# A change to a kernel

A Trainium2 kernel in raw Bass. Each change is traced through the code before it is run; then its result is given, and at the end why.

## The inputs

From the reference program:

~~~python
D_MODEL = 1024
BATCH = 1
SEQ = 512
DEPTH = 1
D_RWKV = D_MODEL
RWKV_HEAD = 64
RWKV_HEADS = D_RWKV // RWKV_HEAD
LORA_W = 64
LORA_A = 64
LORA_G = 128
DECAY_SCALE = math.exp(-0.5)
GN_EPS = 64e-5
D_CONV = D_MODEL
CONV_WIDTH = 31
N_EXPERTS = 64
TOP_K = 8
N_GROUPS = 8
TOPK_GROUPS = 4
D_EXPERT = 256
D_SHARED = 256
ROUTED_SCALE = 2.5
MOE_BLOCK = 1024
N_BRANCH = 2
LN_EPS = 1e-5
RW_SPLITS = (D_RWKV, D_RWKV, D_RWKV, LORA_W, LORA_W, LORA_A, LORA_A, LORA_G)
RW_COLS = sum(RW_SPLITS)
P_TOTAL = RW_COLS + 2 * D_CONV + N_BRANCH * D_MODEL
kernel_name = "hybrid_rwkv7_conformer_moe_encoder"
_drawn_inputs = setup_inputs
def setup_inputs(seed: int = 0) -> dict:
    key = jax.random.key(seed)
    ks = iter(jax.random.split(key, 48))
    L, D, E, F, Fs = DEPTH, D_MODEL, N_EXPERTS, D_EXPERT, D_SHARED
    beta = (8.0 * DEPTH) ** -0.25
    nrm = lambda shape, s: jax.random.normal(next(ks), shape, jnp.float32) * s
    uni = lambda shape, lo, hi: jax.random.uniform(next(ks), shape, jnp.float32, lo, hi)
    gain = lambda shape: 1.0 + nrm(shape, 0.05)
    return {
        "x": nrm((BATCH, SEQ, D), 1.0),
        "c": nrm((BATCH, D), 1.0),
        "ada_w": nrm((L, D, 6 * D), 0.5 * D ** -0.5),
        "ada_b": nrm((L, 6 * D), 0.02),
        "w_in": nrm((L, D, P_TOTAL), D ** -0.5),
        "shift_mu": uni((L, 2, RW_COLS), 0.0, 0.5),
        "w0": uni((L, 2, D_RWKV), -5.0, 1.0),
        "w_up": nrm((L, 2, LORA_W, D_RWKV), 0.1),
        "a0": nrm((L, 2, D_RWKV), 0.2),
        "a_up": nrm((L, 2, LORA_A, D_RWKV), 0.5 * LORA_A ** -0.5),
        "g_up": nrm((L, LORA_G, D_RWKV), LORA_G ** -0.5),
        "k_k": 0.85 + nrm((L, D_RWKV), 0.05),
        "k_a": gain((L, D_RWKV)),
        "r_k": nrm((L, RWKV_HEADS, RWKV_HEAD), 0.1),
        "lnx_w": gain((L, D_RWKV)),
        "lnx_b": nrm((L, D_RWKV), 0.02),
        "conv_w": nrm((L, CONV_WIDTH, D_CONV), CONV_WIDTH ** -0.5),
        "conv_b": nrm((L, D_CONV), 0.02),
        "cnorm_w": gain((L, D_CONV)),
        "cnorm_b": nrm((L, D_CONV), 0.02),
        "cpw_w": nrm((L, D_CONV, D), beta * D_CONV ** -0.5),
        "cpw_b": nrm((L, D), 0.02),
        "gate_b": nrm((L, N_BRANCH, D), 0.1),
        "w_o": nrm((L, D, D), beta * D ** -0.5),
        "ln1_w": gain((L, D)),
        "ln1_b": nrm((L, D), 0.02),
        "router_w": nrm((L, D, E), D ** -0.5),
        "router_b": nrm((L, E), 0.01),
        "exp_gate": nrm((L, E, D, F), D ** -0.5),
        "exp_up": nrm((L, E, D, F), D ** -0.5),
        "exp_down": nrm((L, E, F, D), beta * F ** -0.5),
        "sh_gate": nrm((L, D, Fs), D ** -0.5),
        "sh_up": nrm((L, D, Fs), D ** -0.5),
        "sh_down": nrm((L, Fs, D), beta * Fs ** -0.5),
        "ln2_w": gain((L, D)),
        "ln2_b": nrm((L, D), 0.02),
    }
def setup_inputs(seed=0):
    import zlib
    import numpy as np
    out = dict(_drawn_inputs(seed))
    spreads = {}
    factors = {'lnx_b': 2.804, 'conv_b': 2.867, 'cnorm_b': 3.016, 'ln2_b': 2.943, 'cnorm_w': 2.823}
    for name, (base, spread) in spreads.items():
        noise = np.random.default_rng([zlib.crc32(name.encode()), seed]).standard_normal(out[name].shape)
        drawn = base * np.exp(spread * noise) if base else spread * noise
        out[name] = __import__('jax').numpy.asarray(drawn.astype(out[name].dtype))
    for name, factor in factors.items():
        out[name] = (out[name] * factor).astype(out[name].dtype)
    return out
~~~

## The kernel

This version passes the check below. Parts that the changes do not touch are left out, as marked.

~~~python
from contextlib import ExitStack
import math
import concourse.bass as bass
from concourse import mybir
F32 = mybir.dt.float32
I32 = mybir.dt.int32
F32R = mybir.dt.float32r
ALU = mybir.AluOpType
ACT = mybir.ActivationFunctionType
AX_X = mybir.AxisListType.X
P = 128
T = 512
D = 1024
KC = D // P
TT = T // P
# ... lines 16 to 26 left out
    def __init__(self, eng, sem, held=None):
        self.eng, self.sem, self.n, self.trip, self.held = eng, sem, 0, 0, held
# ... lines 29 to 51 left out
    def sb(self, name, shape, dt=F32):
        return self.ctx.enter_context(self.nc.sbuf_tensor(f"{self.stage}_{name}", list(shape), dt))
    def ps(self, name, shape=(P, 512)):
        return self.ctx.enter_context(self.nc.psum_tensor(f"{self.stage}_{name}", list(shape), F32))
    def sem(self, name):
        self.sems.append(self.nc.alloc_semaphore(f"{self.stage}_{name}"))
        return self.sems[-1]
HD = 64
C = 64
# ... lines 61 to 65 left out
    def keep(ap, base, pattern, mult, op=ALU.is_ge):
        ch(nc.gpsimd.affine_select(out=ap, in_=ap, compare_op=op, fill=0.0, base=base, pattern=pattern,
                                   channel_multiplier=mult))
# ... lines 69 to 108 left out
def modulation_and_norm(nc, g, x, c, ada_w, ada_b, shift_mu, conv_w, conv_b, cnorm_w, cnorm_b, cpw_b, gate_b,
                        w0, a0, k_k, k_a, r_k, lnx_w, lnx_b, w_in):
    with ExitStack() as ctx:
# ... lines 112 to 128 left out
        mv = s.sb("mv", [P, TT, 2])
        std = s.sb("std", [P, TT])
        rstd = s.sb("rstd", [P, TT])
        acc = [s.ps(f"acc{i}") for i in range(2)]
# ... lines 133 to 140 left out
        silu_done, mod_done, var_done, std_done, xn_done, tp_done, tp_used, dve, masks = (s.sem(n) for n in (
# ... lines 142 to 159 left out
        def _(act):
# ... lines 161 to 163 left out
            def split(vec):
                return vec.rearrange("(k p) -> k p", p=P)
# ... lines 166 to 240 left out
        def _(v):
# ... lines 242 to 280 left out
            def u_of(h):
                cs = slice(4 * h, 4 * h + 4)
# ... lines 283 to 312 left out
RAW, SPLIT, BANKS_P, N_ST = 5, 4, 5, 4
# ... lines 314 to 320 left out
def tap_plan():
    work = {"ha": 0.7, "r": 1.7, "k": 1.7, "v": 1.7, "lora": 1.7}
    quota, ends, credit, done = [], [], 0.0, 0
# ... lines 324 to 334 left out
def projections_and_conv(nc, g, ada_w, ada_b, w_in, cpw_w, w_up, a_up):
    with ExitStack() as ctx:
# ... lines 337 to 366 left out
        stored = [s.sem(f"stored{i}") for i in range(N_ST)]
# ... lines 368 to 371 left out
        S = {n: s.sem(n) for n in names}
# ... lines 373 to 436 left out
        def _(pool):
# ... lines 438 to 440 left out
            def decay_and_rate(d):
                pool.wait_ge(S["th"], 2 * d + 2)
                ch(nc.gpsimd.tensor_scalar(tw[d], tw[d], -DS / 2, -DS / 2, ALU.mult, ALU.add))
                pool.sem_inc(S["logw"], 1)
                ch.mark(nc.gpsimd.tensor_scalar(kd0[:, d], ta[d], par[:, 0, 5:6], par[:, 0, 6:7], ALU.mult, ALU.add))
                ch(nc.gpsimd.tensor_scalar(ta[d], ta[d], 0.5, 0.5, ALU.mult, ALU.add))
                ch(nc.gpsimd.tensor_tensor(kd0[:, d], kd0[:, d], inb0[:, 1], ALU.mult))
                if d == 1:
                    ch(nc.gpsimd.tensor_tensor(sq0, inb0[:, 0], kd0[:, 0], ALU.mult))
                    ch.mark(nc.gpsimd.tensor_scalar(sq0, sq0, par[:, 0, 7:8], None, ALU.mult))
                pool.wait_ge(S["scanned"], d + 1)
                nc.gpsimd.tensor_tensor(tw[d], Ls[d], tw[d], ALU.subtract).then_inc(S["edone"], 1)
                if d == 0:
                    pool.wait_ge(S["kk_rn"], 1)
                    pool.wait_ge(S["kk_done"], 1)
                    ch(nc.gpsimd.tensor_tensor(kk0, kk0, nrm, ALU.mult))
                ch(nc.gpsimd.tensor_tensor(ta[d], ta[d], kk0, ALU.mult))
# ... lines 458 to 643 left out
        def _(v):
# ... lines 645 to 687 left out
            def centre():
                v.wait_ge(S["mean_done"], 1)
                for k in range(KC):
                    nc.vector.tensor_tensor(hc[:, k], hc[:, k], pstat[:], ALU.subtract).then_inc(S["cent"], 1)
# ... lines 692 to 696 left out
            def scan(d):
                v.wait_ge(S["logw"], d + 1)
                r = slice(None) if d == 0 else slice(None, None, -1)
                nc.vector.tensor_tensor_scan(Ls[d][:, r], g["cmask"][:], tw[d][:, r], 0.0, ALU.mult, ALU.add).then_inc(S["scanned"], 1)
# ... lines 701 to 739 left out
def constants(nc, g):
    with ExitStack() as ctx:
        s = Scope(nc, ctx, "const")
        ms, done = s.sem("ms"), s.sem("done")
        block = ctx.enter_context(nc.Block())
        @block.gpsimd
        def _(pool):
            nc.gpsimd.memset(g["ident"][:], 0.0).then_inc(ms, 1)
            nc.gpsimd.memset(g["cz"][:], 0.0).then_inc(done, 1)
            nc.gpsimd.memset(g["sel"][:, 0:7], 0.0).then_inc(done, 1)
            nc.gpsimd.memset(g["sel"][:, 7:8], 1.0).then_inc(done, 1)
            nc.gpsimd.memset(g["sel"][:, 8:15], 0.0).then_inc(done, 1)
            nc.gpsimd.memset(g["mean1024"][:], 1.0 / D).then_inc(done, 1)
            nc.gpsimd.memset(g["eps"][:, 0:1], LN_EPS).then_inc(done, 1)
            nc.gpsimd.memset(g["eps"][:, 1:2], 64e-5).then_inc(done, 1)
            pool.wait_ge(ms, 1)
            nc.gpsimd.affine_select(out=g["ident"][:], in_=g["ident"][:], compare_op=ALU.not_equal, fill=1.0, base=0,
                                    pattern=[[-1, P]], channel_multiplier=1).then_inc(done, 1)
NCH = T // C
# ... lines 759 to 762 left out
HALF_C = C // 2
# ... lines 764 to 766 left out
RAS = 3
BL = 16
NB = C // BL
HEADS = [slice(h * HD, (h + 1) * HD) for h in range(2)]
# ... lines 771 to 773 left out
FILL = {0: {"A": (("TQ", 0),), "B": (("Z", 1), ("TV", 0), ("Z", 2)), "C": (("Z", 3), ("MV", 0), ("GB", 2)), "D": (("Z", 4), ("TB", 0)),
            "E": (("Z", 5), ("TK", 0), ("GB", 3), ("ZW", 4)), "F": (("Z", 6), ("GK", 1), ("Z", 7)), "G": (("SS", 2),), "H": (("G", 0),),
            "I": ()},
        1: {"A": (("TQ", 0),), "B": (("Z", 1), ("MEAN", -1), ("Z", 2)), "C": (("Z", 3), ("MV", 0), ("KN", 2)), "D": (("Z", 4), ("TB", 0)),
# ... lines 778 to 784 stand in the diff
            n, k, end = J - 1, k, JOBS
        elif name in BY_PAIR:
# ... lines 787 to 793 left out
class UnitUses:
    def __init__(self):
        self.use, self.of, self.taken = {}, {}, 0
        self.take(FIRST)
        for J in range(JOBS):
# ... lines 799 to 812 left out
def rwkv(nc, g, w_up, a_up, g_up):
    plan = UnitUses()
    uses = plan.use
    with ExitStack() as ctx:
# ... lines 817 to 831 left out
        GC = g["GC"]
        QR = [g[f"QR{i}"] for i in range(3)] + [s.sb("QR3", [P, 2, NCH, C])]
        KB = [g[f"KB{i}"] for i in range(3)] + [s.sb("KB3", [P, 2, NCH, C])]
        RAs = [s.sb(f"RA{i}", [P, NCH, C]) for i in range(RAS)]
# ... lines 836 to 839 left out
        Tts = [land[0], s.sb("Tt1", [P, NCH, C])]
        Tn = s.sb("Tn", [P, NCH, C])
        Us = [[s.sb(f"U{d}{level}", [P, NCH, C]) for level in range(2)] for d in range(2)]
# ... lines 843 to 851 left out
        sbank, ybank, tbank, xbank = (s.ps(n) for n in ("sbank", "ybank", "tbank", "xbank"))
        X = xbank[:, 0:BL * BL].rearrange("p (i j) -> p i j", i=BL)
        full = [s.sem(f"full{i}") for i in range(UNITS)]
        free = [s.sem(f"free{i}") for i in range(UNITS)]
# ... lines 856 to 859 left out
        S = {n: s.sem(n) for n in names}
        in_ready = [s.sem(f"in_ready{i}") for i in range(3)]
        wst_ready, fin_ready = ([s.sem(f"{n}{i}") for i in range(2)] for n in ("wst_ready", "fin_ready"))
# ... lines 863 to 877 left out
        def rows_of(image, d, c):
            return bass.AP(image.tensor, d * IMAGE + c * NB * CORNER, [[C, HD], [PLANE, NCH], [1, C]])
# ... lines 880 to 884 left out
        def _(sp):
            sp.sem_inc(in_ready[0], 48)
            sp.sem_inc(wst_ready[0], 64)
            def load_inputs(p):
                if p >= 3:
                    wait_full(sp, ("TV", 2 * (p - 3), 0))
                    sp.wait_ge(S["bon_done"], p - 2)
# ... lines 892 to 903 stand in the diff
            def load_gate(p):
                if p >= 1:
                    wait_read(sp, ("G", p - 1, 0))
                sp.dma_start(gst[:], g_up[0, :, p * P:(p + 1) * P]).then_inc(S["gst_ready"], 16)
            def load_fin(p):
# ... lines 909 to 911 left out
                sp.dma_start(fin[p % 2][:, 1], g["yb"][p]).then_inc(fin_ready[p % 2], 16)
            def from_gram(s, d):
                if d == 0:
                    sp.wait_ge(S["ra_read"], 2 * s + 1)
                    src = RAs[(2 * s) % RAS]
# ... lines 917 to 921 left out
                for c in range(2):
                    sp.dma_start(rows_of(g["gram"], d, c), src[HEADS[c]]).then_inc(S[f"dumped{d}"], 16)
            def blocks_of(s, d):
# ... lines 925 to 927 left out
                sp.dma_start(XR[HEADS[d]], corners_of(g["gram"], d * HD, HD)).then_inc(S["blocks"], 16)
            def to_images(s):
# ... lines 930 to 935 left out
                sp.dma_start(corners_of(g["solved"], 0, P), XS[:]).then_inc(S["stored"], 16)
                sp.wait_ge(S["stored"], 16 * (s + 1))
                if s >= 1:
                    wait_full(sp, ("AC", 2 * (s - 1), 0))
                for c in range(2):
                    sp.dma_start(land[0][HEADS[c]], rows_of(g["solved"], 0, c)).then_inc(S["landed0"], 16)
                if s >= 1:
                    sp.wait_ge(S["u_full"], 4 * s - 1)
# ... lines 944 to 952 stand in the diff
            sp.wait_ge(S["zeroed"], 4)
            for d in range(2):
                for c in range(2):
                    sp.dma_start(rows_of(g["solved"], d, c), Us[0][0][HEADS[c]]).then_inc(S["cleared"], 16)
# ... lines 957 to 960 left out
            for p in range(PAIRS - 1):
                if p + 2 < PAIRS:
                    load_inputs(p + 2)
# ... lines 964 to 972 left out
        def _(pool):
# ... lines 974 to 976 left out
            def decay_and_rate(q):
                p, d = divmod(q, 2)
                pool.wait_ge(S["th"], q + 1)
# ... lines 980 to 986 stand in the diff
                nc.gpsimd.tensor_tensor(Es[:], Ls[:], lw[:], ALU.subtract).then_inc(S["edone"], 1)
            def bonus_terms(p):
                if p >= 1:
                    wait_read(pool, ("BO", p - 1, 0))
                ch(nc.gpsimd.tensor_tensor(sq[:], inb[p % 3][:, 0], kd[:, 0], ALU.mult))
                nc.gpsimd.tensor_scalar(sq[:], sq[:], par[:, p, 7:8], None, ALU.mult).then_inc(S["rkk"], 1)
            def keys(q):
                p, d = divmod(q, 2)
                kp, Qq, Kq = kk[p % 2], QR[q % QS], KB[q % QS]
                if d == 0:
                    wait_read(pool, ("KN", p, 0))
# ... lines 998 to 1009 left out
                pool.sem_inc(S["bd_ready"], 1)
            def bonus(p):
                wait_read(pool, ("BO", p, 0))
# ... lines 1013 to 1018 left out
            def level_masks():
                for d, (low, high) in enumerate(((mlow, mup), (mup, mlow))):
                    ch.mark(nc.gpsimd.memset(mj[d][:, 1], 0.0))
                    for b in range(2):
                        ch.mark(nc.gpsimd.tensor_scalar(mj[d][:, 0, b], low[:, 4], side[:, b:b + 1], -1.0, ALU.mult, ALU.mult))
                    ch.wait()
                    ch(nc.gpsimd.memset(mj[d][:, 1, d], -1.0))
# ... lines 1026 to 1042 stand in the diff
                if J + 3 < JOBS:
                    decay_and_rate(J + 3)
# ... lines 1045 to 1053 left out
        def _(pe):
# ... lines 1055 to 1064 left out
            def mm(out, lhsT, rhs, start=True, stop=True):
                return nc.tensor.matmul(out, lhsT, rhs, start=start, stop=stop)
# ... lines 1067 to 1096 left out
            def spread(key):
                name, p, _ = key
                pe.wait_ge(S["rn_ready" if name == "KN" else "rd_ready"], p if name == "KN" else p + 1)
# ... lines 1100 to 1104 left out
            def bonus(key):
                pe.wait_ge(S["rkk"], key[1] + 1)
# ... lines 1107 to 1110 left out
            def gram(key):
                name, q, _ = key
                of = 1 if name == "GB" else 0
                pe.wait_ge(S["bd_ready"], q + 1)
                o = begin(key)
                for i, h, c in crossed():
                    hs, n = HEADS[h], 2 * i + c
                    ins = mm(o[HEADS[c], h, i * P:(i + 1) * P], KB[q % QS][hs, of, n], QR[q % QS][hs, 0:2, n])
                end(ins, key)
            def turn(key):
                name, J, _ = key
                p = J // 2
                if name == "TV":
                    pe.wait_ge(in_ready[p % 3], 48 * (p // 3 + 1))
                o = begin(key)
                for i in range(QUAD):
                    ns = slice(2 * i, 2 * i + 2)
                    src = {"TV": inb[p % 3][:, 2, i * P:(i + 1) * P], "TQ": flat(QR[J % QS][:, 0, ns]), "TK": flat(KB[J % QS][:, 0, ns]),
                           "TB": flat(KB[J % QS][:, 1, ns])}[name]
                    ins = nc.tensor.transpose(o[:, 0, i * P:(i + 1) * P], src, g["ident"][:])
                end(ins, key)
            def values(key):
                _, J, _ = key
                wait_read(pe, ("TV", J - J % 2, 0))
                wait_read(pe, ("GK", J, 0))
                o = begin(key)
                for n in range(NCH):
# ... lines 1138 to 1143 stand in the diff
                    pe.wait_ge(S["t5a"], J)
                    pe.wait_ge(S["t5d"], J)
                else:
# ... lines 1147 to 1160 stand in the diff
                pe.wait_ge(S["t5a"], J + 1)
                pe.wait_ge(S["t5d"], J + 1)
# ... lines 1163 to 1165 left out
                for n in range(NCH):
                    at = (n % QUAD) * P
                    for cs in HEADS:
                        ins = mm(o[cs, n // QUAD, at:at + P], Tts[J % 2][cs, n], flat(W[cs, n]))
                end(ins, key)
            def read_out(J):
# ... lines 1172 to 1175 left out
                wait_read(pe, ("GB", J, 0))
# ... lines 1177 to 1181 left out
            def sums(J, at):
# ... lines 1183 to 1185 left out
                for i in range(QUAD):
                    for h in range(2):
                        n, c = QUAD * h + i, 2 * i + of_y
                        cs, ks = slice(c * C, (c + 1) * C), HEADS[of_y]
# ... lines 1190 to 1192 left out
                    for h in range(2):
# ... lines 1194 to 1196 left out
                        cs, ks = slice(c * C, (c + 1) * C), HEADS[of_s]
# ... lines 1198 to 1201 left out
            def state(J, n):
                c = order(J % 2)[n]
                cs = slice(c * C, (c + 1) * C)
# ... lines 1205 to 1257 left out
        def _(act):
# ... lines 1259 to 1296 left out
            def last_level(J):
                act.wait_ge(S["t_full"], 2 * J + 2)
                d = J % 2
                rows, cs = slice(d * HALF_C, (d + 1) * HALF_C), slice((1 - d) * HALF_C, (2 - d) * HALF_C)
# ... lines 1301 to 1303 left out
            def next_state(J, n):
                c = order(J % 2)[n]
                act.wait_ge(S["s_full"], 7 * J + n + 1)
                nc.scalar.activation(Sb[:, (n + 1) % 2], sbank[:, c * C:(c + 1) * C], ACT.Copy,
                                     scale=GC[:, J % 8, c:c + 1]).then_inc(S["s_ready"], 1)
# ... lines 1309 to 1323 left out
            def read(key):
                name, n, _ = key
                if name in ("SS", "VAR"):
                    root(key)
                elif name == "GB":
                    gram_half(key)
                elif name in ("KN", "DV", "GK", "MEAN"):
                    pass
                elif name == "TQ":
                    copied(key, W[:, :, 0].rearrange("p (h i) t -> p h i t", h=2), by_head(wait_full(act, key)))
                elif name == "MV":
                    copied(key, W[:, :, 1], wait_full(act, key)[:, 0].rearrange("p (n t) -> p n t", n=NCH), scale=-1.0)
                elif name == "TB":
                    copied(key, RBs[n % QS][:, :, 1].rearrange("p (h i) t -> p h i t", h=2), by_head(wait_full(act, key)))
                elif name in ("TV", "TK"):
                    copied(key, (Vtm if name == "TV" else Kt)[:].rearrange("p (h i) t -> p h i t", h=2), by_head(wait_full(act, key)))
                elif name == "ZW":
                    tanh_parts(key)
                elif name == "BO":
                    if n >= 3:
                        act.wait_ge(S["merged"], n - 2)
                    copied(key, bon[n % 3][:], wait_full(act, key)[:, 0])
                elif name == "G":
                    if n >= 2:
                        act.wait_ge(S["merged"], n - 1)
                    copied(key, gbuf[n % 2][:], wait_full(act, key)[:, 0])
            for done in ("th", "exps", "exp_before"):
                act.sem_inc(S[done], 2)
            for done in ("kk_done", "kk_sq"):
# ... lines 1353 to 1361 stand in the diff
            for J in range(JOBS):
                p, d = divmod(J, 2)
# ... lines 1364 to 1399 left out
        def _(v):
            ch = Chain(v, S["vchain"])
            v.sem_inc(S["scanned"], 2)
            def norm_inverse(p):
                wait_read(v, ("SS", p, 0))
                ch(nc.vector.tensor_scalar(nrm[:], nrm[:], 1e-12, None, ALU.max))
                nc.vector.reciprocal(rn[:], nrm[:]).then_inc(S["rn_ready"], 1)
# ... lines 1407 to 1412 left out
                now_read(nc.vector.tensor_tensor(kk[p % 2][:], kk[p % 2][:], o[:, 0], ALU.mult), ("KN", p, 0))
            def scan(q):
                v.wait_ge(S["logw"], q + 1)
                v.wait_ge(S["exps"], q)
                r = slice(None) if q % 2 == 0 else slice(None, None, -1)
                nc.vector.tensor_tensor_scan(Ls[:, r], cmask[:], lw[:, r], 0.0, ALU.mult, ALU.add).then_inc(S["scanned"], 1)
            def gram_read(key):
                name, q, _ = key
                d = q % 2
                if name == "GB":
                    v.wait_ge(S["ra_read"], q + 1)
                    o = wait_full(v, key)[:].rearrange("p h (i a t) -> p h i a t", i=QUAD, a=2)
                    ins = nc.vector.tensor_tensor(RBs[q % QS][:, :, 0].rearrange("p (h i) t -> p h i t", h=2), o[:, :, :, 1],
                                                  rep(rep(mg[:, d, 1], QUAD), 2), ALU.mult)
                else:
                    o = wait_full(v, key)
                    ins = nc.vector.tensor_tensor(MKs[d][:].rearrange("p u a t -> p u (a t)"),
                                                  o[:].rearrange("p b (i t) -> p (b i) t", i=QUAD), rep(flat(mg[:, d]), NCH), ALU.mult)
                now_read(ins, key)
# ... lines 1432 to 1435 left out
            def start(J):
                v.wait_ge(S[f"landed{J % 2}"], 32 * (J // 2 + 1))
                if J % 2 == 0:
                    if J > 0:
                        v.wait_ge(S["u_full"], 2 * J)
                    turned(Tn, land[0]).then_inc(S["start_ready"], 1)
                else:
                    if J > 1:
                        wait_full(v, ("AC", J - 2, 0))
                    turned(Tts[1], land[1]).then_inc(S["start_ready"], 1)
# ... lines 1446 to 1448 left out
            def solve(ks):
                for k in ks:
                    shape = [P, k, BL - k]
                    part = tmp[:, 0:k, 0:BL - k]
                    ch(nc.vector.tensor_tensor(part, XR[:, 0:k, k:k + 1].broadcast_to(shape), X[:, k:k + 1, k:BL].broadcast_to(shape), ALU.mult))
                    ch(nc.vector.tensor_tensor(X[:, 0:k, k:BL], X[:, 0:k, k:BL], part, ALU.subtract))
                    if k == 1:
                        nc.vector.tensor_copy(XS[:], X).then_inc(S["solved"], 1)
# ... lines 1457 to 1459 left out
            def centre(key):
                o = wait_full(v, key)
                now_read(nc.vector.tensor_tensor(yf[:], yf[:], o[:, 0], ALU.subtract), key)
                wait_read(v, key)
                v.sem_inc(S["cent"], 1)
# ... lines 1465 to 1478 left out
            def below(J, level):
                v.wait_ge(S["u_full"], 2 * J + level + 1)
# ... lines 1481 to 1485 left out
                else:
                    cs = slice(d * HALF_C, (d + 1) * HALF_C)
# ... lines 1488 to 1493 left out
            def raise_level(J):
                Tt = Tts[J % 2]
                v.wait_ge(S["t_full"], 2 * J + 1)
                half = slice((1 - J % 2) * BL, (2 - J % 2) * BL)
                part = in_pairs(Tt[:])[:, :, half]
                nc.vector.tensor_tensor(part, part, in_pairs(tbank[:].rearrange("p (n t) -> p n t", n=NCH))[:, :, half], ALU.add).then_inc(S["tt_ready"], 1)
                v.wait_ge(S["tt_ready"], J + 1)
                turned(Tn, Tt).then_inc(S["tn_ready"], 1)
            def last_level(J):
                v.wait_ge(S["t_full"], 2 * J + 2)
                d = J % 2
# ... lines 1505 to 1524 stand in the diff
                p, d = divmod(J, 2)
                merging = d == 0 and p >= 2
                solving = d == 1 and p + 1 < PAIRS
                if solving:
                    solve_first(p + 1)
                    solve(range(15, 9, -1))
# ... lines 1531 to 1533 left out
                else:
                    if p >= 1:
                        centre(("MEAN", p - 1, 0))
# ... lines 1537 to 1588 left out
TOP_GROUPS, TOP_K = 4, 8
# ... lines 1590 to 1597 left out
BIG = 1e30
NO_ROW = 65536
# ... lines 1600 to 1606 stand in the diff
    with ExitStack() as ctx:
        s = Scope(nc, ctx, "mix")
        wo = s.sb("wo", [P, KC, D])
        rows = s.sb("rows", [P, 5, D])
# ... lines 1611 to 1615 left out
        mv = s.sb("mv", [P, 2])
        rstd = s.sb("rstd", [P, 2 * TT])
# ... lines 1618 to 1633 left out
        before = s.sb("before", [P, P])
# ... lines 1635 to 1646 left out
        (u2_normed, scaled, x_in, rows_in, sh_in, mixed, mix_read, var1, std1, u2_ready, tp_done, tp_read, u2_out, cols_set,
         rt_in, h_done, gate_read, up_read, shd_in, sh_silu, logit, score, sel_done, dve, consts, a_ready,
         pos_done, pos_read, cnt_done, nb_ready, ci_done, m_ready, eb_done, x1_out, pc, acc_sem, row1) = (s.sem(n) for n in (
# ... lines 1650 to 1862 left out
def moe(nc, g, exp_gate, exp_up, exp_down, ln2_w, ln2_b):
    with ExitStack() as ctx:
# ... lines 1865 to 1871 left out
        S_ = s.sb("S", [P, TT, P], BF16)
# ... lines 1873 to 1905 left out
        def _(sp):
# ... lines 1907 to 1919 left out
            def ups(b):
                for k in range(2):
                    e = expert(sp, b + 1 + k)
                    sp.wait_ge(w_split, 4 * (b + k))
                    load_up(b + 1 + k, 1 - k, e)
# ... lines 1925 to 2088 left out
        def _(v):
# ... lines 2090 to 2101 left out
            def rows(b, q):
                v.wait_ge(i_done, b + 1)
                ch(nc.vector.tensor_reduce(val[:, bass.ds(b, 1)].rearrange("p a c -> p (a c)"), pI[:, 0:GRP * GCOLS].rearrange("p (a c) -> p a c", a=GRP), AX_X, ALU.add))
                nc.vector.tensor_scalar(idx[q][:], val[:, bass.ds(b, 1), 0], float(NO_ROW), None, ALU.add).then_inc(i_ready, 1)
# ... lines 2106 to 2157 left out
def last_norm(nc, g, out):
    with ExitStack() as ctx:
        s = Scope(nc, ctx, "last")
        rows = g["last_rows"]
        yb = s.sb("yb", [P, TT, TOP_K, D])
# ... lines 2163 to 2220 stand in the diff
                    ch.mark(nc.vector.tensor_tensor(acc[:, t, hs], acc[:, t, hs], bank[2 * t + h][:], ALU.add))
                ch.wait()
                ch(nc.vector.tensor_tensor(acc[:, t], acc[:, t], rows[:, 0], ALU.mult))
                ch(nc.vector.scalar_tensor_tensor(acc[:, t], g["x1"][:, t], ALPHA, acc[:, t], ALU.mult, ALU.add))
                for h in range(2):
# ... lines 2226 to 2246 stand in the diff
def hybrid_encoder_layer(nc, a, out):
    with ExitStack() as ctx:
        ctx.enter_context(nc.allow_non_contiguous_dma("columns of parameters"))
        def sb(name, shape, dt=F32):
            return ctx.enter_context(nc.sbuf_tensor(name, shape, dt))
# ... lines 2252 to 2259 left out
        for name, shape in (("mod", (1, MODS * D)), ("rkv", (3, KC, P, T)), ("lora", (3, P, T)), ("gate", (2, KC, P, T)),
                            ("yb", (KC, P, T)), ("u2d", (T, D)), ("ybuf", (T * TOP_K, D)),
# ... lines 2262 to 2317 left out
~~~

## The check

Each version is built for the chip and then run in the instruction-level simulator with its race detector on. The run must end, and the outputs must be finite and agree with the reference within bounds. A version can fail by a data race, a semaphore race, a deadlock, NaN or inf, wrong values, a read of memory that it has not written, or a refusal by the build. The simulator fills memory that was never written with NaN and refuses most reads of bytes that still belong to an earlier tile.

## Change 1, to the kernel above

~~~diff
--- before.py
+++ after.py
@@ -778,7 +778,7 @@
             "E": (("Z", 5), ("TK", 0), ("ZW", 4)), "F": (("Z", 6), ("VAR", -1), ("GK", 1), ("Z", 7)), "G": (("BO", 1),), "H": (),
             "I": (("DV", -1),)}}
 BY_PAIR = ("MEAN", "VAR", "DV", "SS", "KN", "BO", "G")
-FIRST = (("GB", 0, 0), ("GB", 1, 0), ("GK", 0, 0), ("ZW", 2, 0), ("SS", 1, 0), ("KN", 1, 0), ("BO", 0, 0), ("ZW", 3, 0))
+FIRST = (("GB", 0, 0), ("GB", 1, 0), ("GK", 0, 0), ("SS", 1, 0), ("ZW", 2, 0), ("KN", 1, 0), ("BO", 0, 0), ("ZW", 3, 0))
 def fills(J, at):
     for name, k in FILL[J % 2][at]:
         if name == "Z":
@@ -892,12 +892,8 @@
                     sp.wait_ge(S["bd_ready"], 2 * (p - 2))
                 if p >= 2:
                     sp.wait_ge(S["th"], 2 * (p - 1))
-                rows(p)
-                ups(p)
-            def rows(p):
                 for j in range(3):
                     sp.dma_start(inb[p % 3][:, j], g["rkv"][j, p]).then_inc(in_ready[p % 3], 16)
-            def ups(p):
                 for d in range(2):
                     for w, up in enumerate((w_up, a_up)):
                         sp.dma_start(wst[p % 2][HEADS[d if w == 0 else 1 - d], w], up[0, d, :, p * P:(p + 1) * P]).then_inc(wst_ready[p % 2], 16)
@@ -944,9 +940,8 @@
                     sp.wait_ge(S["start_ready"], 2 * s)
                 for c in range(2):
                     sp.dma_start(land[1][HEADS[c]], rows_of(g["solved"], 1, c)).then_inc(S["landed1"], 16)
-            ups(1)
             from_gram(0, 0)
-            rows(1)
+            load_inputs(1)
             from_gram(0, 1)
             blocks_of(0, 0)
             blocks_of(0, 1)
@@ -980,7 +975,6 @@
                 nc.gpsimd.tensor_scalar(lw[:], tw[:], -DS / 2, -DS / 2, ALU.mult, ALU.add).then_inc(S["logw"], 1)
                 ch.mark(nc.gpsimd.tensor_scalar(kd[:, d], ta[:], par[:, p, 5:6], par[:, p, 6:7], ALU.mult, ALU.add))
                 ch(nc.gpsimd.tensor_scalar(bb[:], ta[:], 0.5, 0.5, ALU.mult, ALU.add))
-                pool.wait_ge(in_ready[p % 3], 48 * (p // 3 + 1))
                 ch(nc.gpsimd.tensor_tensor(kd[:, d], kd[:, d], inb[p % 3][:, 1], ALU.mult))
                 pool.wait_ge(S["scanned"], q + 1)
                 pool.wait_ge(S["logw"], q + 1)
@@ -1026,17 +1020,17 @@
                     ch.mark(nc.gpsimd.tensor_scalar(mj[d][:, 1, d], mj[d][:, 1, d], side[:, 1 - d:2 - d], None, ALU.mult))
                 ch.wait()
                 pool.sem_inc(S["masks"], 1)
-            for done in ("bd_ready", "logw", "edone"):
-                pool.sem_inc(S[done], 2)
-            pool.sem_inc(S["rkk"], 1)
             for d in range(2):
                 for level in range(2):
                     nc.gpsimd.memset(Us[d][level][:], 0.0).then_inc(S["zeroed"], 1)
+            for done in ("logw", "edone", "bd_ready"):
+                pool.sem_inc(S[done], 2)
+            pool.sem_inc(S["rkk"], 1)
             ch(nc.gpsimd.memset(I16[:], 0.0))
             nc.gpsimd.affine_select(out=I16[:], in_=I16[:], compare_op=ALU.not_equal, fill=1.0, base=0,
                                     pattern=[[1, BL], [-1, BL]], channel_multiplier=0).then_inc(S["unit_mat"], 1)
+            decay_and_rate(2)
             level_masks()
-            decay_and_rate(2)
             keys(2)
             for J in range(JOBS):
                 p, d = divmod(J, 2)
@@ -1138,6 +1132,12 @@
                     for cs in HEADS:
                         ins = mm(o[cs, 0, n * C:(n + 1) * C], MKs[J % 2][cs, n, 0], Vtm[cs, n])
                 end(ins, key)
+            def halves(J, h):
+                d = J % 2
+                return [slice(h * HD + b * HALF_C, h * HD + (b + 1) * HALF_C) for b in (d, 1 - d)]
+            def at_half(J, n, far):
+                b = 1 - J % 2 if far else J % 2
+                return slice(n * C + b * HALF_C, n * C + (b + 1) * HALF_C)
             def off_product(J, level):
                 if level == 0:
                     pe.wait_ge(S["start_ready"], J + 1)
@@ -1147,14 +1147,23 @@
                     pe.wait_ge(S["tn_ready"], J + 1)
                 rhs = land[1] if level == 0 and J % 2 == 1 else Tn
                 for n in range(NCH):
-                    for cs in HEADS:
-                        ins = mm(tbank[cs, n * C:(n + 1) * C], RAs[J % RAS][cs, n], rhs[cs, n])
+                    for h, cs in enumerate(HEADS):
+                        if level == 0:
+                            ins = mm(tbank[cs, n * C:(n + 1) * C], RAs[J % RAS][cs, n], rhs[cs, n])
+                        else:
+                            near, far = halves(J, h)
+                            ins = mm(tbank[far, at_half(J, n, 0)], RAs[J % RAS][near, n, at_half(J, 0, 1)], rhs[near, n, at_half(J, 0, 0)])
                 ins.then_inc(S["u_full"], 1)
             def step_inverse(J, level):
                 pe.wait_ge(S["u_read"], 2 * J + level + 1)
+                Tt, U = Tts[J % 2], Us[J % 2][level]
                 for n in range(NCH):
-                    for cs in HEADS:
-                        ins = mm(tbank[cs, n * C:(n + 1) * C], Us[J % 2][level][cs, n], Tts[J % 2][cs, n])
+                    for h, cs in enumerate(HEADS):
+                        if level == 0:
+                            ins = mm(tbank[cs, n * C:(n + 1) * C], U[cs, n], Tt[cs, n])
+                        else:
+                            near, far = halves(J, h)
+                            ins = mm(tbank[near, at_half(J, n, 1)], U[far, n, at_half(J, 0, 0)], Tt[far, n, at_half(J, 0, 1)])
                 ins.then_inc(S["t_full"], 1)
             def apply_inverse(J):
                 key = ("AC", J, 0)
@@ -1353,9 +1362,9 @@
                 act.sem_inc(S[done], 1)
             read(("GB", 0, 0))
             read(("GB", 1, 0))
-            read(("ZW", 2, 0))
             squares(1)
             read(("SS", 1, 0))
+            read(("ZW", 2, 0))
             read(("BO", 0, 0))
             exps(2)
             read(("ZW", 3, 0))
@@ -1505,20 +1514,18 @@
                 rows, cs = slice(HD + d * HALF_C, HD + (d + 1) * HALF_C), slice((1 - d) * HALF_C, (2 - d) * HALF_C)
                 nc.vector.tensor_copy(Tts[d][rows, :, cs], tbank[rows].rearrange("p (n t) -> p n t", n=NCH)[:, :, cs]).then_inc(S["t5d"], 1)
             gram_read(("GB", 0, 0))
-            v.wait_ge(S["ra_read"], 2)
+            gram_read(("GB", 1, 0))
             turn_gram(1)
-            gram_read(("GB", 1, 0))
             gram_read(("GK", 0, 0))
-            scan(2)
+            norm_inverse(1)
             v.wait_ge(S["unit_mat"], 1)
             solve_first(0)
-            solve(range(15, 12, -1))
-            norm_inverse(1)
-            solve(range(12, 8, -1))
+            solve(range(15, 9, -1))
             normed_keys(1)
-            solve(range(8, 0, -1))
+            scan(2)
+            solve(range(9, 0, -1))
+            start(0)
             scan(3)
-            start(0)
             v.wait_ge(S["masks"], 1)
             v.wait_ge(S["zeroed"], 4)
             for J in range(JOBS):
@@ -1600,7 +1607,6 @@
 GRP, GCOLS = 3, 4
 FIRST_OWN, OWN = 7, 4
 ON_PE = 5
-PAIRED = 2
 def row_of(vec):
     return vec.partition_broadcast(P)
 def mix_and_route(nc, g, x, w_o, ln1_w, ln1_b, router_w, router_b, sh_gate, sh_up, sh_down):
@@ -2163,58 +2169,57 @@
         acc = s.sb("acc", [P, TT, D])
         st = s.sb("st", [P, TT, 2, 6])
         mv = s.sb("mv", [P, TT, 2])
-        rstd = s.sb("rstd", [P, TT])
+        rstd, shift = s.sb("rstd", [P, TT]), s.sb("shift", [P, TT])
         bank = [s.ps(f"bank{i}") for i in range(8)]
-        var_done, std_done, out_ready, stored, dve, summed, paired = (s.sem(n) for n in (
-            "var_done std_done out_ready stored dve summed paired").split())
+        (normed, scaled, last_ready, var_done, std_done, ready, out_ready, stored, dve, summed, paired) = (s.sem(n) for n in (
+            "normed scaled last_ready var_done std_done ready out_ready stored dve summed paired").split())
         yb_in = [s.sem(f"yb_in{n}") for n in range(2 * TT)]
         block = ctx.enter_context(nc.Block())
         @block.sync
         def _(sp):
             y3 = g["ybuf"].rearrange("(t k) d -> t k d", k=TOP_K)
             for t in range(TT):
+                sp.dma_start(yb[:, t, ON_PE:], y3[t * P:(t + 1) * P, ON_PE:]).then_inc(yb_in[2 * t + 1], 16)
                 sp.dma_start(yb[:, t, 0:ON_PE], y3[t * P:(t + 1) * P, 0:ON_PE]).then_inc(yb_in[2 * t], 16)
-                sp.dma_start(yb[:, t, ON_PE:], y3[t * P:(t + 1) * P, ON_PE:]).then_inc(yb_in[2 * t + 1], 16)
             for t in range(TT):
-                sp.wait_ge(out_ready, t + 1)
+                if t < TT - 1:
+                    sp.wait_ge(out_ready, t + 1)
+                else:
+                    sp.wait_ge(last_ready, 1)
                 sp.dma_start(out[0, t * P:(t + 1) * P], acc[:, t]).then_inc(stored, 16)
             sp.wait_ge(stored, 16 * TT)
         @block.tensor
         def _(pe):
-            def shared(t):
+            for t in range(TT):
                 for h in range(2):
                     for f in range(2):
                         nc.tensor.matmul(bank[2 * t + h][:], g["u1T"][:, f, t * P:(t + 1) * P],
                                          g["shd"][:, f, h * 512:(h + 1) * 512], start=(f == 0), stop=False)
-            def routed(t):
+            for t in range(TT):
                 pe.wait_ge(yb_in[2 * t], 16)
                 for h in range(2):
                     for k in range(ON_PE):
                         ins = nc.tensor.matmul(bank[2 * t + h][:], g["ident"][:], yb[:, t, k, h * 512:(h + 1) * 512],
                                                start=False, stop=(k == ON_PE - 1))
                     ins.then_inc(summed, 1)
-            shared(0)
-            shared(1)
-            for t in range(TT):
-                routed(t)
-                if t + 2 < TT:
-                    shared(t + 2)
         @block.scalar
         def _(act):
             for t in range(TT):
                 act.wait_ge(var_done, t + 1)
                 nc.scalar.activation(rstd[:, t:t + 1], mv[:, t, 1:2], ACT.Sqrt, bias=g["eps"][:, 0:1]).then_inc(std_done, 1)
+                act.wait_ge(ready, t + 1)
+                nc.scalar.activation(acc[:, t], acc[:, t], ACT.Identity, scale=rstd[:, t:t + 1], bias=shift[:, t:t + 1]) \
+                  .then_inc(normed, 1)
         @block.vector
         def _(v):
             ch = Chain(v, dve)
-            def on_vector(t):
+            for t in range(TT):
                 v.wait_ge(yb_in[2 * t + 1], 16)
-                if t < PAIRED:
+                if t < TT - 1:
                     v.wait_ge(paired, t + 1)
                 else:
                     ch(nc.vector.tensor_tensor(yb[:, t, ON_PE], yb[:, t, ON_PE], yb[:, t, ON_PE + 1], ALU.add))
                 ch(nc.vector.tensor_tensor(acc[:, t], yb[:, t, ON_PE], yb[:, t, TOP_K - 1], ALU.add))
-            def centre(t):
                 for h in range(2):
                     v.wait_ge(summed, 2 * t + h + 1)
                     hs = slice(h * 512, (h + 1) * 512)
@@ -2226,21 +2231,27 @@
                     ch.mark(nc.vector.bn_stats(st[:, t, h], acc[:, t, h * 512:(h + 1) * 512]))
                 ch.wait()
                 nc.vector.bn_aggr(mv[:, t], st[:, t]).then_inc(var_done, 1)
-                v.wait_ge(var_done, t + 1)
-                ch(nc.vector.scalar_tensor_tensor(acc[:, t], acc[:, t], mv[:, t, 0:1], rows[:, 1], ALU.subtract, ALU.mult))
-            def scale(t):
                 v.wait_ge(std_done, t + 1)
                 ch(nc.vector.reciprocal(rstd[:, t:t + 1], rstd[:, t:t + 1]))
-                nc.vector.scalar_tensor_tensor(acc[:, t], acc[:, t], rstd[:, t:t + 1], rows[:, 2], ALU.mult, ALU.add).then_inc(out_ready, 1)
-            for t in range(TT):
-                on_vector(t)
-                centre(t)
-                scale(t)
+                nc.vector.scalar_tensor_tensor(shift[:, t:t + 1], mv[:, t, 0:1], -1.0, rstd[:, t:t + 1], ALU.mult, ALU.mult) \
+                  .then_inc(ready, 1)
+            v.wait_ge(normed, TT)
+            t = TT - 1
+            ch(nc.vector.tensor_tensor(acc[:, t], acc[:, t], rows[:, 1], ALU.mult))
+            nc.vector.tensor_tensor(acc[:, t], acc[:, t], rows[:, 2], ALU.add).then_inc(last_ready, 1)
         @block.gpsimd
         def _(pool):
-            for t in range(PAIRED):
+            def shift_rows(t):
+                pool.wait_ge(normed, t + 1)
+                nc.gpsimd.tensor_tensor(acc[:, t], acc[:, t], rows[:, 1], ALU.mult).then_inc(scaled, 1)
+                pool.wait_ge(scaled, t + 1)
+                nc.gpsimd.tensor_tensor(acc[:, t], acc[:, t], rows[:, 2], ALU.add).then_inc(out_ready, 1)
+            for t in range(TT - 1):
                 pool.wait_ge(yb_in[2 * t + 1], 16)
                 nc.gpsimd.tensor_tensor(yb[:, t, ON_PE], yb[:, t, ON_PE], yb[:, t, ON_PE + 1], ALU.add).then_inc(paired, 1)
+                if t >= 1:
+                    shift_rows(t - 1)
+            shift_rows(TT - 2)
 _INS = """x c ada_w ada_b w_in shift_mu w0 w_up a0 a_up g_up k_k k_a r_k lnx_w lnx_b conv_w conv_b cnorm_w
 cnorm_b cpw_w cpw_b gate_b w_o ln1_w ln1_b router_w router_b exp_gate exp_up exp_down sh_gate sh_up sh_down
 ln2_w ln2_b""".split()
~~~

### Trace

1. Hunks, in order.
- `FIRST`: ("SS",1,0) moves ahead of ("ZW",2,0), which alters the startup unit order.
- SP: `rows` and `ups` fold into `load_inputs`. The startup calls become `from_gram(0, 0)`, `load_inputs(1)`, `from_gram(0, 1)`. Touches inb[1], wst[1], in_ready[1], wst_ready[1].
- Pool: `decay_and_rate` loses its in_ready wait, the `Us` memsets precede the seeds, and `decay_and_rate(2)` precedes `level_masks()`.
- PE: level 1 of `off_product` and `step_inverse` uses 32x32 pieces of RAs, Tn, Us and Tts into `tbank`.
- ACT: `squares(1)` and SS 1 precede ZW 2.
- DVE: startup order changes, and the solve is split 15..10 and 9..1.
- `PAIRED` goes.
- `last_norm`: new `shift`, `normed`, `scaled`, `last_ready` and `ready`; ACT normalises, Pool applies weight and bias for tiles 0..2, DVE for tile 3.

2. Startup order. Do PE and ACT agree on the order? `FIRST` is now GB0, GB1, GK0, SS1, ZW2, KN1, BO0, ZW3. ACT reads GB0, GB1, SS1, ZW2, BO0, ZW3, and DVE reads GB0, GB1, GK0, KN1. Each is a subsequence of `FIRST`. The PE startup loop is in left-out lines, and the `FIRST` table feeds `UnitUses`, so the unit numbers move with it.

3. Is there a startup cycle?
- DVE reads GB0 and GB1. `gram_read` of GB 1 has `v.wait_ge(S["ra_read"], q + 1)`, which is 2, so `turn_gram(1)` keeps the order that the removed explicit wait gave it.
- DVE then reaches `norm_inverse(1)`, which needs SS 1. That needs `squares(1)` on ACT, and the pair-1 rows loaded after `from_gram(0, 0)`, whose wait is ra_read 1. DVE is not needed for that.
- `solve_first(0)` needs unit_mat, which Pool issues before `decay_and_rate(2)`.
- `normed_keys(1)` needs KN 1 on PE, hence rn_ready (given) and ZW 2 issued ahead of it on PE.
- `scan(2)` needs logw 3. Pool adds it after th 3 and only then waits scanned 3.
- ACT `exps(2)` then has its inputs, and `keys(2)` follows.
- `scan(3)` needs logw 4 from `decay_and_rate(3)` at J=0. That waits for th 4, which is ZW 3 on ACT after `exps(2)`. `start(0)` now precedes `scan(3)` and needs only landed0, from the SP path fed by `solved`.
No cycle appears.

4. Solve ranges: range(15, 9, -1) is 15..10 and range(9, 0, -1) is 9..1. Fifteen steps, each once, as before; k=1 still increments `solved`.

5. Removed `pool.wait_ge(in_ready[p % 3], 48 * (p // 3 + 1))`. Pool reads `inb[p % 3][:, 1]` in `decay_and_rate`. What orders the three row DMAs before it? The DMA page of the Trainium skill says DMAs from one queue have no completion order. Is there a chain from in_ready? At q=2 Pool waits th >= 3, and th 3 comes from ZW 2 on ACT. In the new ACT order `squares(1)` and SS 1 are ahead of ZW 2. `squares` needs pair 1's key rows to form the SS operand; its body is left out, so its in_ready wait is unseen. If it is there, ACT passes in_ready[1] >= 48 before issuing ZW 2, and th >= 3 covers the rows. In the old order ZW 2 preceded squares, which is where the explicit wait was needed. The two edits fit each other.

6. The same question later. `decay_and_rate(2p+4)` runs at J=2p+1 and waits th 2p+5. By `FILL`, ZW 2p+4 is at E of J=2p and SS p+2 at G of J=2p. `squares(p+2)` sits somewhere in left-out ACT lines, so whether it precedes that ZW is not shown. Pool's own J=2p waits (keys, bonus) may also cover it. SP issued those loads much earlier. This stays open as the main risk. At J=2p+2 the odd direction uses the same rows, later still.

7. Seeds. bd_ready, logw, edone and rkk now rise after the `Us` memsets were issued. Their consumers wait on values, so this only delays. masks now rises after `decay_and_rate(2)`. That call waits on scan(2), which DVE issues before its masks wait, so there is no cycle.

8. PE level 1 at J=0 (d=0), h=0: near = 0:32, far = 32:64. The `off_product` output is tbank[32:64, n*64+0..32], from RAs[0:32, n, 32:64] and Tn[0:32, n, 0:32]. The full product adds RAs[far, far].T @ Tn[far, near]; is it lost? At this point Tn is the transpose of a 32-block-diagonal inverse, so Tn[far, near] is zero. For J=1, h=1: near = 96:128, far = 64:96, columns near 32:64. The shapes are K=32, M=32, N=32. The TensorE page of the Trainium skill allows starts of 0/32/64/96, so position 96 is legal by it.

9. What does `below(J, 1)` read? Its columns are d*32..d*32+32, the near half, and the mask `mj[d][:, 1, d]` is -1 times side[1-d], zero on near rows. If it reads all rows, the near rows hold finite level-0 results of tbank, written by `step_inverse` level 0, so there is no NaN times zero. The row selection is left out, yet either choice gives the wanted block.

10. `step_inverse` level 1 writes tbank[near, far columns] from U[far, near] and Tt[far, far]. U's near rows are zero from the mask or the memset, so dropping them changes nothing. The readers: ACT takes rows d*32.., columns (1-d)*32..; DVE takes rows 64+d*32.., the same columns. These are exactly the written blocks for h=0 and h=1.

11. PSUM order. Level 1 writes wait on tn_ready, after DVE's `raise_level` read. The step waits u_read 2J+2. The next J's level 0 waits t5a and t5d at J. Concurrent row tiles h=0 and h=1 hit different quadrants of the bank. The PSUM page places its measured collision between row tiles in the same bank and quadrant, which does not occur. Each matmul has start and stop true, so bits cleared in the quadrant cost no partial sum.

12. `last_norm`, names: eleven targets, eleven strings in the same order. `shift` adds 16 bytes. t=0: bn_aggr gives var_done 1, ACT sqrt gives std_done 1, DVE inverts it through `ch`, then shift = (mean * -1) * rstd gives ready 1. ACT waits ready 1; acc[0] was finished through `ch` before bn_stats, whose reads closed at `ch.wait()`. `Identity` computes acc*rstd + shift, the normalised value.

13. Pool: pair 0, pair 1, shift 0, pair 2, shift 1, then shift 2. shift_rows(0) waits normed 1, which needs paired 1 only. shift_rows(1) waits normed 2, needing paired 2. DVE t=2 waits paired 3, given after shift 0. The scaled waits are 1, 2, 3 against serial increments. out_ready reaches 3. DVE waits normed 4, finishes tile 3, and last_ready becomes 1. SP waits out_ready 1, 2, 3, then last_ready. No cycle, no shared acc tile. Both engines only read rows[:, 1] and rows[:, 2].

14. PE in `last_norm` opens all eight banks 2t+h first, each with its own start, then adds the routed parts; DVE waits summed 2t+h+1. Yb slots 5, 6 and 7 are summed for every t: 5 and 6 on Pool for t<3 and on DVE for t=3, then 7 on DVE. `PAIRED` has no printed use left.

15. Weighing: arithmetic, counts and operand rules close. The riskiest access is Pool's unguarded read of inb[:, 1]. At startup ACT doing `squares(1)` before ZW 2 would cover it, with th as the carrier; the steady state rests on unprinted lines. The matched reordering of `FIRST`, ACT and SP suggests a coherent version. The forecast is a pass, with a data race on inb as the alternative.

Verdict before the run: it passes the check (chance of passing: 80 in 100).

### Result

The version passed the check.

## Why change 1 passed

A near version deadlocked:

~~~text
DeadlockException: Deadlock detected!
simulate(): machine quiescent with 15 timeline(s) still parked — deadlock:
  Core 0: PE waits for DVE, DVE waits for PE.
  The program has branches, so an instruction said to be still to come may never run.
  Core 0: PE is stuck at I-4900 (EventSemaphore, just before kernel.py:1066): rwkv_free1 (Sem103) is 4 and must be >= 5. DVE
~~~

From that version to this one (the hunks that bear on the fault; 13 others are left out):

~~~diff
--- before.py
+++ after.py
@@ -1129,10 +1123,4 @@
                            "TB": flat(KB[J % QS][:, 1, ns])}[name]
                     ins = nc.tensor.transpose(o[:, 0, i * P:(i + 1) * P], src, g["ident"][:])
-            def halves(J, h):
-                d = J % 2
-                return [slice(h * HD + b * HALF_C, h * HD + (b + 1) * HALF_C) for b in (d, 1 - d)]
-            def at_half(J, n, far):
-                b = 1 - J % 2 if far else J % 2
-                return slice(n * C + b * HALF_C, n * C + (b + 1) * HALF_C)
                 end(ins, key)
             def values(key):
@@ -1145,4 +1133,10 @@
                         ins = mm(o[cs, 0, n * C:(n + 1) * C], MKs[J % 2][cs, n, 0], Vtm[cs, n])
                 end(ins, key)
+            def halves(J, h):
+                d = J % 2
+                return [slice(h * HD + b * HALF_C, h * HD + (b + 1) * HALF_C) for b in (d, 1 - d)]
+            def at_half(J, n, far):
+                b = 1 - J % 2 if far else J % 2
+                return slice(n * C + b * HALF_C, n * C + (b + 1) * HALF_C)
             def off_product(J, level):
                 if level == 0:
~~~

The easiest thing to break is where the new helpers stand. In this version `turn` still finishes with `end(ins, key)` after its four transposes, and `halves` and `at_half` follow the `end(ins, key)` of `values`, so both unit users still call `end`.

The near version put both helpers, at the indentation of `def turn` itself, between the `ins = nc.tensor.transpose(...)` line and the closing `end(ins, key)`, so the first `def` ends `turn` early. The `end(ins, key)` that follows is then the last line of `at_half`, behind its `return`, and never runs. TV, TQ, TK and TB are therefore transposed without that call. The body of `end` is left out, but `wait_full` on those units is what the call must satisfy.

The message fits: PE is parked because "rwkv_free1 (Sem103) is 4 and must be >= 5", with PE and DVE waiting on each other. Likely a unit's full count stayed short, its readers never released it, and PE could not pass a wait for that read, such as `wait_read(pe, ("TV", J - J % 2, 0))` in `values`. DVE's own wait is not printed.

Thirteen other hunks between the two versions are not printed; the hunk's line numbers suggest that the near version lacked at least this change's SP and Pool edits ahead of that point. Their absence alone does not explain the message, since the passing kernel at the top lacks them too. The rule comes from the code: Python's block structure and the begin/end protocol. A run of the near version with only `end` restored: not run.

On a chip. No chip run of this version is shown, and a pass in the simulator leaves that open.

The trace in hindsight. The forecast was right. The trace checked the level 1 blocks in steps 8 to 11 but never asked whether `turn` and `values` still reach `end(ins, key)` around the inserted helpers, which is where the near version broke. Step 3 rested partly on unseen lines (who increments `ra_read`), step 5 on the unseen wait in `squares`, step 6 on the unprinted place of `squares(p+2)`, and step 9 on the unseen row choice in `below`. The pass, with the race detector on, settles for the simulator the doubt over Pool's read of `inb[p % 3][:, 1]` without its own wait, and the startup order. It does not show which wait protects that read.

To carry over. When local helpers are inserted among functions that close with a signalling call such as `end(ins, key)`, check by indentation that each function still reaches that call and that it has not fallen behind another function's `return`.
